# A change to a kernel

A Trainium2 kernel in raw Bass. Each change is traced through the code before it is run; then its result is given, and at the end why.

## The inputs

From the reference program:

~~~python
D_MODEL = 1024
BATCH = 1
SEQ = 512
DEPTH = 2
CTX_LEN = 256
GRID_W = 64
HEAD_DIM = 64
N_HEADS_A = (D_MODEL // 2) // HEAD_DIM
N_KV_A = N_HEADS_A // 4
GQA_GROUP = N_HEADS_A // N_KV_A
WINDOW = 128
BLOCK = 128
BAND = BLOCK + 2 * WINDOW
CONV_CH = D_MODEL // 4
CONV_W = 3
DIFF_DIM = 32
N_HEADS_C = (D_MODEL // 4) // (2 * DIFF_DIM)
N_EXPERTS = 16
EXPERT_FF = D_MODEL
CAPACITY_FACTOR = 2
ROPE_THETA = 10000.0
EPS = 1e-6
NEG_INF = -1e30
A_Q = N_HEADS_A * HEAD_DIM
A_KV = N_KV_A * HEAD_DIM
C_QK = N_HEADS_C * 2 * DIFF_DIM
C_V = N_HEADS_C * 2 * DIFF_DIM
PROJ_SPLITS = (A_Q, A_KV, A_KV, CONV_CH, CONV_CH, CONV_CH, C_QK, C_QK, C_V)
PROJ_DIM = A_Q + 2 * A_KV + 3 * CONV_CH + 2 * C_QK + C_V
MIX_DIM = A_Q + CONV_CH + C_V
kernel_name = 'hybrid_parallel_heads_ec_moe_dit'
_drawn_inputs = setup_inputs
def setup_inputs(seed: int = 0) -> dict:
    key = jax.random.key(seed)
    ks = jax.random.split(key, 20)
    D = D_MODEL
    f32 = jnp.float32
    def nrm(k, shape, s):
        return jax.random.normal(k, shape, f32) * s
    return {
        'x': nrm(ks[0], (BATCH, SEQ, D), 1.0),
        'c': nrm(ks[1], (BATCH, D), 1.0),
        'ctx': nrm(ks[2], (BATCH, CTX_LEN, D), 1.0),
        'c_ctx': nrm(ks[3], (D,), 1.0),
        'w_ada': nrm(ks[4], (DEPTH, D, 6 * D), 0.5 * D ** -0.5),
        'b_ada': nrm(ks[5], (DEPTH, 6 * D), 0.02),
        'norm1': 1.0 + nrm(ks[6], (DEPTH, D), 0.02),
        'norm2': 1.0 + nrm(ks[7], (DEPTH, D), 0.02),
        'w_in': nrm(ks[8], (DEPTH, D, PROJ_DIM), D ** -0.5),
        'w_out': nrm(ks[9], (DEPTH, MIX_DIM, D), MIX_DIM ** -0.5),
        'attn_sink': nrm(ks[10], (DEPTH, N_HEADS_A), 0.5),
        'conv_w': nrm(ks[11], (DEPTH, CONV_W, CONV_CH), CONV_W ** -0.5),
        'diff_lambda': nrm(ks[12], (DEPTH, 4, DIFF_DIM), 0.1),
        'diff_subln': 1.0 + nrm(ks[13], (DEPTH, 2 * DIFF_DIM), 0.02),
        'router': nrm(ks[14], (DEPTH, D, N_EXPERTS), D ** -0.5),
        'w_gate': nrm(ks[15], (DEPTH, N_EXPERTS, D, EXPERT_FF), D ** -0.5),
        'w_up': nrm(ks[16], (DEPTH, N_EXPERTS, D, EXPERT_FF), D ** -0.5),
        'w_down': nrm(ks[17], (DEPTH, N_EXPERTS, EXPERT_FF, D), EXPERT_FF ** -0.5),
        'norm_final': 1.0 + nrm(ks[18], (D,), 0.02),
    }
def setup_inputs(seed=0):
    import zlib
    import numpy as np
    out = dict(_drawn_inputs(seed))
    spreads = {}
    factors = {'norm1': 5.367,
     'norm2': 6.235,
     'attn_sink': 8.0,
     'diff_subln': 190.915,
     'norm_final': 23.819,
     'diff_lambda': 2.739}
    for name, (base, spread) in spreads.items():
        noise = np.random.default_rng([zlib.crc32(name.encode()), seed]).standard_normal(out[name].shape)
        drawn = base * np.exp(spread * noise) if base else spread * noise
        out[name] = __import__('jax').numpy.asarray(drawn.astype(out[name].dtype))
    for name, factor in factors.items():
        out[name] = (out[name] * factor).astype(out[name].dtype)
    return out
~~~

## The kernel

This version passes the check below. Parts that the changes do not touch are left out, as marked.

~~~python
import math
from contextlib import ExitStack
import numpy as np
import concourse.bass as bass
from concourse import mybir
F32 = mybir.dt.float32
F32R = mybir.dt.float32r
BF16 = mybir.dt.bfloat16
U32 = mybir.dt.uint32
ALU = mybir.AluOpType
ACT = mybir.ActivationFunctionType
AX_X = mybir.AxisListType.X
# ... lines 13 to 18 left out
RING = 12
SLOT = 2048
# ... lines 21 to 52 left out
def build_program(nc, x, ctx, w_ada, w_adat, w_ahead, c_rows, w_in, w_out, router, w_gate, w_up, w_down, norm_final, small_in, rope, numbers, out):
# ... lines 54 to 57 left out
    SEQ, CTX = x.shape[1], ctx.shape[1]
# ... lines 59 to 62 left out
    NE = router.shape[3]
# ... lines 64 to 74 left out
    UNITS_E = 12
# ... lines 76 to 82 left out
    silu_row = nc.dram_tensor("silu_rows", (2, D), F32, kind="Internal").ap()
    ring = sb("ring", [P, RING, SLOT])
    arena_at = nc.sbuf_base
    arena = sb("arena", [P, 25360 + SLOT])
    BIG = 7680
    def area(off, *dims):
        n = int(np.prod(dims))
        ap = arena[:, off:off + n]
        if len(dims) == 2:
            ap = ap.rearrange("p (a b) -> p a b", a=dims[0])
        return ap
    hT = area(0, 8, T)
    convo = area(6144, 2, T)
    products = area(6144, 3 * D // 2).bitcast(BF16).rearrange("p (a k) -> p a k", a=3)
    qT = area(BIG, 4, T)
    kTd = area(BIG + 3072, 2, T)
    v_sb = area(BIG + 4608, NB, P)
    qd = [area(BIG + 5376, 2, T), ring[:, 9, 0:2 * T].rearrange("p (c m) -> p c m", c=2)]
    vd_sb = area(BIG + 6912, NB, 256)
    kd = area(BIG + 8448, 4, T // 2)
    KEY_HALVES = [(0, 1, 4), (2, 3, 5)]
    NPROB = 6
    prob = [area(BIG + 9984 + 769 * n, 769) for n in range(NPROB)]
    PT = [area(BIG + 14598, 6, P), area(BIG + 15366, 6, P)]
    PT += [ring[:, 11, 768 * n:768 * n + 768].rearrange("p (a m) -> p a m", a=6) for n in range(2)]
    dout = ring[:, 10, 0:2 * T].rearrange("p (c m) -> p c m", c=2)
    WK = BIG + 14592
    ropet = area(WK, NX, 192)
    rtmp = area(WK + 768, 512)
    rq = [area(WK + 1280 + 512 * n, 512) for n in range(2)]
    kraw = area(WK + 2304, P)
    rk = [area(WK + 2432 + 2 * P * n, 2 * P) for n in range(2)]
    kprod = area(WK + 2944, P)
    PADX, PADC = SEQ + 2, CTX + 2
    upad = area(BIG + 16134, 2, PADX + PADC)
    n_x = [area(BIG + at, D) for at in (7424, 8448, 10240)]
    n_n = [area(BIG + 11264 + D * n, D) for n in range(2)]
    n_j = area(BIG + 5376, D)
    AHEAD = 2
    ahead = area(BIG + 9472, AHEAD * P)
    ahead_no = area(BIG + 9728, AHEAD * P)
    o_x = [area(BIG + D * n, D) for n in range(3)]
    o_n = [area(BIG + 3072 + D * n, D) for n in range(2)]
    o_h = [area(BIG + 5120 + D * n, 8, P) for n in range(2)]
    g1row = [area(BIG + 7168, D), area(BIG + 8192, D)]
    o_t = area(BIG + 9216, D)
    held = [area(8192 + D * t, D) for t in range(NX)]
    h_n = [area(BIG + 9216 - D * n, D) for n in range(2)]
    MOE1 = BIG + 5120
    onehot = area(BIG + 4608, NX * P)
    last_onehot = area(MOE1 + 1536, NX * P)
    last_yg = area(MOE1 + 512, 512)
    END_BANKS = [(6, 7), (5, 4), (0, 1), (3, 2)]
    xg = [area(BIG + 10240, D), area(MOE1 + 1536, D)]
    sg = [area(BIG + 12032, F), area(MOE1 + 2560, 512)]
    hrow = [area(BIG + 13056, F), sg[1]]
    yg = [area(BIG + 14080, D), area(MOE1 + 3072, 512)]
    work = [area(BIG + 16384, 2 * P), area(MOE1 + 2560, 2 * P)]
    g2row = [area(BIG + 16640, D), area(MOE1 + 3840, 512)]
    AHEAD_SLOTS = 2
    ahead_w = [area(BIG + 10240 + SLOT * n, 2, D) for n in range(AHEAD_SLOTS)]
    ahead_c = area(BIG + 14336, 2, D)
    ahead_p = [area(at, D).bitcast(BF16).rearrange("p (a k) -> p a k", a=2) for at in (BIG + 16640, BIG + 7424)]
    sqd = area(BIG + 8448, 2, T)
# ... lines 147 to 154 stand in the diff
    ident = sb("ident", [P, P])
    identb = sb("identb", [P, P], BF16)
    masks = sb("masks", [P, 2, P], BF16)
    halves = sb("halves", [P, 2])
    LISTS = 80
    sel = sb("sel", [P, NE])
    eps = sb("eps", [P, 1])
    small = sb("small", [P, SMALL])
    pack = small[:, 0:62]
    bcol = small[:, 62:158].rearrange("p (l k) -> p l k", l=DEPTH)
    sinkb = small[:, 158:SMALL]
    sinkp = sinkb.bitcast(BF16)
    sink_rest = arena[:, LAMBDAS:LAMBDAS + 16]
    sink_piece = arena[:, LAMBDAS + 16:LAMBDAS + 24].bitcast(BF16)
    cs = sb("cs", [P, KD, 32])
    modrow = sb("modrow", [P, 512])
    lgpart = [modrow[:, P * n:P * n + P] for n in range(2)]
    modsum = sb("modsum", [P, 4, 2])
    mod = sb("mod", [P, DEPTH, 48, 2])
    acol = sb("acol", [P, DEPTH, 2, KD, 2])
    base_row = cs[:, 0, :].rearrange("p (s e) -> p s e", s=2)
    sel_ctx = cs[:, 1, 0:NE]
    shift_prod = cs[:, 2:6, :].rearrange("p a b -> p (a b)").rearrange("p (k e) -> p k e", k=KD)
    shift_part = cs[:, 6, :]
    lamr = arena[:, 0:LAMBDAS]
    lamp = sb("lamp", [P, DEPTH, 2, DIFF])
    lam2 = sb("lam2", [P, DEPTH, 2])
    nlam = sb("nlam", [P, DEPTH])
    sublc = sb("sublc", [P, DEPTH])
    stat = sb("stat", [P, 3, NB])
    smx = sb("smx", [P, 3, 8])
    rout = sb("rout", [P, DEPTH, KD, 2 * NE])
    aff = sb("aff", [P, NB, NE])
    affm = sb("affm", [P, 2, NB])
    afft = sb("afft", [P, 2, 96])
    vals = sb("vals", [LISTS, CAPX])
    idx = sb("idx", [LISTS, CAPX], U32)
    vpad = sb("vpad", [LISTS, P])
    ipad = sb("ipad", [LISTS, P])
    high = sb("high", [P, 2 * NE])
    first = sb("first", [P, NE])
    apart = sb("apart", [P, NE])
    token = sb("token", [P, NE])
    spread = sb("spread", [P, 4])
    gT = sb("gT", [P, 2, NE])
    iT = sb("iT", [CAP, NE], U32)
    jT = sb("jT", [P, 2, NE], U32)
    gcur = sb("gcur", [P, 2])
    gidx = sb("gidx", [CAP, 1], U32)
    cidx = sb("cidx", [CAPC, 1], U32)
    sidx = sb("sidx", [P, 2], U32)
    rootx = sb("rootx", [P, 1])
    perch = sb("perch", [1, 5, 2])
    psum = es.enter_context(nc.psum_tensor("psum", [P, 4096], F32))
    def bank(b, n=512, off=0):
        return psum[:, b * 512 + off:b * 512 + off + n]
    units = []
    where = {}
    def plan(key, srcs):
        where[key] = len(units)
        units.extend(srcs)
    def ada_units(l, g):
        return [(w_ada[l, g, h], 4) for h in range(2)]
    def win_units(l):
        order = [0, 1, 2, 6, 7, 8, 3, 5, 4]
        return [(w_in[l, j], 8) for j in order]
    def wout_units(l):
        return [(w_out[l, h], 2) for h in range(4)]
    LONG_UNITS, LONG_SLOTS = w_adat.shape[1], 5
    AHEAD_UNITS = w_ahead.shape[1]
    assert 4 * HEAD_GROUPS == 2 * AHEAD_UNITS == 4 * NX
    LONG_CHUNK = 4 * HEAD_GROUPS
    LONG_CHUNKS = 2 * LONG_UNITS
    assert LONG_CHUNK + LONG_CHUNKS == 4 * GROUPS
    for g in range(HEAD_GROUPS):
        plan(("ada", 0, g), ada_units(0, g))
    for l in range(DEPTH):
        win_all = win_units(l)
        plan(("winA", l), win_all[0:3])
        plan(("winD", l), win_all[3:6])
        for tile in range(3):
            plan(("winC", l, tile), win_all[6 + tile:7 + tile])
        plan(("wout", l), wout_units(l))
        turn = RING + len(EXTRA[l])
        plan(("exp", l), [None for m in range(UNITS_E * NE) if m % turn < RING])
    ahead_sum = sem("ahead_sum")
    ahead_landed = [sem(f"ahead_landed{s}") for s in range(AHEAD_SLOTS)]
    s_ahead_c = sem("ahead_c_rows")
    long_sum = sem("long_sum")
    long_landed = [sem(f"long_landed{s}") for s in range(LONG_SLOTS)]
    s_crow = sem("c_rows_loaded")
    s_crs = sem("c_rows_silu")
    s_crd = sem("silu_row_stored")
    free = sem("ring_free")
    landed = [sem(f"ring_landed{s}") for s in range(RING)]
    extra_landed = [sem(f"extra_landed{s}") for s in range(EARLY[1] + len(LATE))]
# ... lines 251 to 257 stand in the diff
    def long_place(l, m):
        turn, u = divmod(m, TURN[l])
        u = place_in_turn(l, u)
        if u < RING:
            n = where[("exp", l)] + u
            return ring[:, n % RING, :], landed[n % RING], 16 * (n // RING + 1 + turn)
# ... lines 264 to 271 stand in the diff
    fgain = long_place(DEPTH - 1, FGAIN_UNIT)[0][:, 0:D]
    def spent(n):
        beside = UNITS_E * NE - len(range(where[("exp", 0)], where[("winA", 1)]))
        return n + beside * (n >= where[("winA", 1)])
    def slot(n, k):
        return ring[:, n % RING, :].rearrange("p (k m) -> p k m", k=k)
    def long_slot(l, j):
        return ring[:, (where[("winC", l, 0)] + j) % RING, :].rearrange("p (a k) -> p a k", a=2)
    def c_row(l, s):
        return long_slot(l, LONG_SLOTS)[:, s, :]
    def long_streams(l):
        return 2 if l < DEPTH - 1 else 1
    def long_loaded(l, u):
        before = sum(len(range(u % LONG_SLOTS, LONG_UNITS, LONG_SLOTS)) for j in range(l))
        return long_landed[u % LONG_SLOTS], 16 * (before + u // LONG_SLOTS + 1)
    def long_summed(l, units):
        return long_sum, sum(LONG_CHUNKS * long_streams(j) for j in range(l)) + 2 * units * long_streams(l)
    LONG_A = [(0, 0, 4, 4, 5, 8, 8, 8), (0, 2, 2, 3, 3, 3, 4, 4)]
    LONG_D = [(7, 5, 5, 5, 5, 0, 0), (3, 3, 3, 2, 0, 0, 0)]
    for l in range(DEPTH):
        assert sum(LONG_A[l]) + sum(LONG_D[l]) == LONG_CHUNKS * long_streams(l)
    def arrive(e, n):
        e.wait_ge(landed[n % RING], 16 * (n // RING + 1))
    s_const = sem("const_made")
    s_cload = sem("const_loaded")
    s_lamr = sem("lambdas_then_router_loaded")
    s_cs = sem("silu_ready")
    s_row = sem("ada_row")
    s_adaT = sem("ada_transposed")
    s_col = sem("ada_col")
    s_lamx = sem("lambda_sums")
    dch = sem("dve_chain")
    ach = sem("act_chain")
    pch = sem("pool_chain")
    s_norm = [sem("norm_scales1"), sem("norm_scales2")]
    s_lam = sem("lambda_ready")
    s_nf = sem("final_gain_loaded")
    s_num = sem("first_then_all_numbers_loaded")
    f_sum = sem("final_summed")
    last_lat = sem("last_latents_down")
    lat_yg = sem("last_latents_gated")
    ahead_mm = sem("ahead_rows_summed")
    ahead_x = sem("ahead_rows_complete")
    first_in = [sem(f"first_in{j}") for j in range(3)]
    first_tab = sem("first_rope_table")
    lead_in = [sem(f"lead_in{j}") for j in range(3)]
    f_rms = sem("final_rms")
    f_out = sem("final_scaled")
    s_end = sem("out_stored")
    chains = {"d": 0, "a": 0, "p": 0}
    def dlink(e, ins):
        chains["d"] += 1
        ins.then_inc(dch, 1)
        e.wait_ge(dch, chains["d"])
    def alink(e, ins):
        chains["a"] += 1
        ins.then_inc(ach, 1)
        e.wait_ge(ach, chains["a"])
    def plink(e, ins):
        chains["p"] += 1
        ins.then_inc(pch, 1)
        e.wait_ge(pch, chains["p"])
    def nq(l):
        return NB if l < DEPTH - 1 else NX
    class Step:
        pass
    def attention(l):
        steps = []
        for kind in "DW":
            for b in range(nq(l)):
                for n in range(HD):
# ... lines 343 to 346 left out
                    elif kind == "D":
# ... lines 348 to 386 left out
    def conv_plan(l):
# ... lines 388 to 390 left out
        plan = [(j, "main", ks) for j in range(6) for ks in (range(4), range(4, 8))]
        plan += [(j, "ctx", ks) for j in range(6) for ks in (range(4), range(4, 8))]
        for skipped in (14, 16):
            plan.insert(skipped, (None, None, range(0)))
        return plan
    def conv_piece(l, i):
        plan = conv_plan(l)
        return plan[i] if 0 <= i < len(plan) else (None, None, range(0))
# ... lines 399 to 415 left out
    def signals(l):
# ... lines 417 to 421 left out
        s |= dict.fromkeys("S nm exp".split(), 16 * n)
# ... lines 423 to 433 left out
        s |= dict(tab=16 * (l > 0), gx=gates, gxe=gates - 1, g2e=1, po=n - 1, gat=16 * NE, gc=NE)
# ... lines 435 to 444 left out
    class Layer:
        def __init__(self, l):
            self.base = {name: sum(SIGNALS[j][name] for j in range(l)) for name in stage_sem}
        def __getitem__(self, name):
            return stage_sem[name]
        def __call__(self, name, value):
            return stage_sem[name], value + self.base[name]
    LS = [Layer(l) for l in range(DEPTH)]
# ... lines 453 to 462 left out
    def lam_init(l):
        return 0.8 - 0.6 * math.exp(-0.3 * l)
# ... lines 465 to 470 left out
    def rows_landed(l, t):
        if t < 3:
            return (lead_in if l else first_in)[t], 16
        return LS[l](f"nx{t % 3}", 16 * (t // 3))
    def table_landed(l):
        return LS[l]("tab", 16) if l else (first_tab, 16)
    def done_a(l, t):
        return LS[l]("pa", t + 1) if t < NB - 1 else (free, spent(where[("winA", l)]) + 3)
    def done_b(l, t):
        return LS[l]("pb", t + 1) if t < NB - 1 else (free, spent(where[("winD", l)]) + 3)
    def conv_done(l, j, part):
        if part == "main":
            if l < DEPTH - 1:
                return LS[l]("cm", j + 1)
            if j % 2 == 0:
                return LS[l]("cm", j // 2 + 1)
        elif j % 2 == 0:
            return LS[l]("cx", j // 2 + 1)
        return free, spent(where[("winC", l, j // 2)]) + 1
    def done_o(l, t):
        return LS[l]("po", t + 1) if t < nq(l) - 1 else (free, spent(where[("wout", l)]) + 4)
    GATE0, UP, GATE, DOWN, DOWN_LAST = 0, 4, 8, 12, 8
# ... lines 493 to 495 left out
    def unit_no(l, e, m):
        return e * UNITS_E + (spent(where[("exp", l)]) + m)
# ... lines 498 to 506 left out
    def column(t, e):
        return t[:, e:e + 1] if isinstance(e, int) else t[:, bass.ds(e, 1)]
    ada_order = [(0, g) for g in range(HEAD_GROUPS)]
    block = es.enter_context(nc.Block())
    @block.sync
    def _(sp):
        def load(n):
            if n >= RING:
                sp.wait_ge(free, spent(n) - RING + 1)
            src, k = units[n]
            sp.dma_start(slot(n, k), src).then_inc(landed[n % RING], 16)
        def load_long_ada(l, u):
            if u >= LONG_SLOTS:
                sp.wait_ge(*long_summed(l, u - LONG_SLOTS + 1))
            sp.dma_start(long_slot(l, u % LONG_SLOTS), w_adat[l, u]).then_inc(long_landed[u % LONG_SLOTS], 16)
        def first_rows(t):
            sp.dma_start(n_x[t], x[0, toks(t), :]).then_inc(first_in[t], 16)
        n = 0
        sp.dma_start(small[:], small_in[:, 0:SMALL]).then_inc(s_cload, 16)
        for l in range(DEPTH):
            base = where[("exp", l)]
            while n < base:
                if n == 2:
                    first_rows(0)
                if l == 0 and n == where[("winA", 0)]:
                    first_rows(1)
                if l == 0 and n == where[("winA", 0)] + 2:
                    first_rows(2)
                if l == 0 and n == where[("winA", 0)] + 3:
                    sp.dma_start(ropet, rope).then_inc(first_tab, 16)
                if l and n == where[("winA", l)] + 3:
                    sp.wait_ge(*LS[l - 1]("sc", 16 * NE))
                    sp.wait_ge(*LS[l - 1]("sk", 16 * NE))
                    for j in range(AHEAD, 3):
                        sp.dma_start(n_x[j], res[toks(j), :]).then_inc(lead_in[j], 16)
                    for j in range(AHEAD, 3):
                        sp.wait_ge(*rows_landed(l, j))
                if n == where[("winD", l)]:
                    sp.wait_ge(free, spent(where[("winC", l, 0)] + LONG_SLOTS) - RING + 1)
                    if l == 0:
                        sp.dma_start(long_slot(l, LONG_SLOTS),
                                     c_rows.rearrange("(a s) k -> a s k", a=1).broadcast_to([P, 2, D])).then_inc(s_crow, 16)
                    else:
                        sp.wait_ge(s_crd, 16)
                        sp.dma_start(c_row(l, 0), silu_row[0:1, :].broadcast_to([P, D])).then_inc(s_crow, 16)
                    for u in range(2):
                        load_long_ada(l, u)
                if n == where[("winC", l, 0)]:
                    for u in range(2, LONG_UNITS):
                        load_long_ada(l, u)
                    sp.wait_ge(*long_summed(l, LONG_UNITS))
                    if l == 0:
                        sp.wait_ge(s_crd, 16)
                if l == DEPTH - 1 and n == where[("wout", l)] + 3:
                    sp.wait_ge(*LS[l]("S", 8 * nq(l)))
                load(n)
                n += 1
            wv = [w[l] for w in (w_gate, w_up, w_down)]
            sp.wait_ge(*LS[l]("AV", 6 * nq(l)))
            sp.wait_ge(*LS[l]("dnorm", SQUARE_CHUNKS))
            def load_long(which, expert, m0):
                for q in range(4):
                    m = m0 + q
                    dst, sem_of, _ = long_place(l, m)
                    if m < TURN[l] and place_in_turn(l, m) < RING:
                        sp.wait_ge(free, spent(base) + place_in_turn(l, m) + 1 - RING)
                    elif m >= TURN[l]:
                        sp.wait_ge(free, spent(base) + m + 1 - TURN[l])
                    if l < DEPTH - 1 and m == RING + EARLY[l] - 1:
                        sp.wait_ge(*LS[l]("gl", 16))
                    if m == RING + EARLY[l]:
# ... lines 578 to 584 stand in the diff
                            for j in range(2):
                                sp.wait_ge(*LS[l](f"stn{j}", 16 * len(range(j, nq(l), 2))))
                    if l == DEPTH - 1 and m == TURN[l] - 1:
                        for j in range(2):
                            sp.wait_ge(*LS[l](f"stn{j}", 16 * len(range(j, nq(l), 2))))
                    sp.dma_start(dst.rearrange("p (k n) -> p k n", k=2), wv[which][expert, q]).then_inc(sem_of, 16)
            m = 0
            for e in range(NE):
                for which, expert in expert_loads(l, e):
                    load_long(which, expert, m)
                    m += 4
            if l < DEPTH - 1:
                n = where[("winA", l + 1)]
        sp.wait_ge(free, spent(where[("exp", DEPTH - 1)]) + FGAIN_UNIT + 1)
        sp.wait_ge(*long_place(DEPTH - 1, UNITS_E * NE - 1)[1:])
        sp.dma_start(fgain, norm_final.rearrange("(a n) -> a n", a=1).broadcast_to([P, D])).then_inc(s_nf, 16)
        for t in range(NX):
            sp.wait_ge(f_out, t + 1)
            sp.dma_start(out[0, toks(t), :], held[t]).then_inc(s_end, 16)
        sp.wait_ge(s_end, 16 * NX)
    @block.gpsimd
    def _(pool):
        pool.memset(ident[:], 0.0)
        pool.memset(identb[:], 0.0)
        pool.memset(masks[:], 0.0)
        pool.memset(sel[:], 0.0)
        pool.memset(eps[:], EPS)
        pool.memset(cs[:], 0.0)
        pool.memset(vpad[:], 0.0)
        pool.memset(rout[:], 0.0)
        pool.memset(perch[:], 0.0)
        pool.memset(afft[:], -1.0)
        plink(pool, pool.memset(ipad[:], 0.0))
        for t in (ident, identb):
            pool.affine_select(out=t[:], in_=t[:], compare_op=ALU.not_equal, fill=1.0, base=0,
                               pattern=[[-1, P]], channel_multiplier=1)
        pool.affine_select(out=masks[:, 0, :], in_=masks[:, 0, :], compare_op=ALU.is_ge, fill=MASKED, base=0,
                           pattern=[[1, P]], channel_multiplier=-1)
        pool.affine_select(out=masks[:, 1, :], in_=masks[:, 1, :], compare_op=ALU.is_ge, fill=MASKED, base=0,
                           pattern=[[-1, P]], channel_multiplier=1)
        plink(pool, pool.affine_select(out=sel[:], in_=sel[:], compare_op=ALU.not_equal, fill=1.0, base=0,
                                       pattern=[[-1, NE]], channel_multiplier=1))
        plink(pool, pool.affine_select(out=sel[:], in_=sel[:], compare_op=ALU.not_equal, fill=1.0, base=-32,
                                       pattern=[[-1, NE]], channel_multiplier=1))
        plink(pool, pool.affine_select(out=sel[:], in_=sel[:], compare_op=ALU.not_equal, fill=1.0, base=-64,
                                       pattern=[[-1, NE]], channel_multiplier=1))
        pool.affine_select(out=sel[:], in_=sel[:], compare_op=ALU.not_equal, fill=1.0, base=-96,
                           pattern=[[-1, NE]], channel_multiplier=1).then_inc(s_const, 1)
        for l in range(DEPTH):
            L = LS[l]
            def rows(b):
                if l == 0:
                    return x[0, toks(b), :] if b < NX else ctx[0, (b - NX) * P:(b - NX + 1) * P, :]
                return res[toks(b), :]
            if l:
                pool.wait_ge(*LS[l - 1]("sc", 16 * NE))
                pool.wait_ge(*LS[l - 1]("sk", 16 * NE))
            for t in range(NB):
                if t >= 3:
                    pool.wait_ge(*L("xn", t - 2))
                if t == 3 and l == 0:
                    pool.wait_ge(landed[(where[("winA", 0)] + 2) % RING], 16)
                if t >= 3:
# ... lines 648 to 715 left out
            def gather():
                pool.indirect_dma_start(out=xg[l][0:n_tok, :], out_offset=None, in_=xnd,
                                        in_offset=bass.IndirectOffsetOnAxis(ap=gidx[0:n_tok, 0:1], axis=0)
                                        ).then_inc(L["gat"], 16)
            if l < DEPTH - 1:
# ... lines 721 to 723 left out
                pool.indirect_dma_start(out=xg[l][CAPX:CAP, :], out_offset=None, in_=xnd,
                                        in_offset=bass.IndirectOffsetOnAxis(ap=cidx[:, 0:1], axis=0)
                                        ).then_inc(L["gat"], 16)
# ... lines 727 to 729 left out
            pool.wait_ge(*L("gat", 16))
# ... lines 731 to 733 left out
            if l == DEPTH - 1:
                with pool.Fori(0, NE - 2) as e:
                    pool.wait_ge(*L("gat", e * 16 + 32))
# ... lines 737 to 758 left out
            with pool.Fori(0, NE - 2) as e:
                pool.wait_ge(*L("gat", e * 16 + 32))
# ... lines 761 to 793 left out
    def _(act):
# ... lines 795 to 802 left out
        for l in range(DEPTH):
            L = LS[l]
# ... lines 805 to 877 left out
            def exponent(st, x):
# ... lines 879 to 885 left out
                act.activation(p, scored(st, x), ACT.Exp,
                               bias=smx[:, 0, u % 8:u % 8 + 1], accum_out=smx[:, 1, u % 8:u % 8 + 1]
                               ).then_inc(L["exp"], 1)
            for i in range(len(steps) + 2):
                j, part, ks = conv_piece(l, i - 1)
                if ends(ks) and j < 2:
                    act.wait_ge(*conv_done(l, j, part))
                    at, n = (1, SEQ) if part == "main" else (PADX + 1, CTX)
                    act.activation(upad[:, j, at:at + n], bank(6, n), ACT.Copy).then_inc(L["ce"], 1)
# ... lines 895 to 897 left out
                if i >= 2:
# ... lines 899 to 902 left out
                    for x, buf in enumerate(st.pt):
                        at, n = turned_at(st, x), len(st.blocks)
                        ins = act.activation(PT[buf][:, 0:n, :],
                                             psum[:, at:at + n * P].rearrange("p (a m) -> p a m", a=n), ACT.Copy)
# ... lines 907 to 957 left out
            def silu(e, units_done):
                act.wait_ge(free, units_done)
                act.activation(sg[l][:, 0:n_col], psum[:, 1024:1024 + n_col], ACT.Silu).then_inc(L["silu"], 1)
            for e, _ in body_experts(act):
                silu(e, unit_no(l, e, UP) if isinstance(e, int) and e == 0
                     else unit_no(l, e, GATE + 4 - UNITS_E))
            silu(NE - 1, unit_no(l, NE - 1, GATE + 4 - UNITS_E))
# ... lines 965 to 971 left out
    def _(pe):
# ... lines 973 to 979 left out
        def ada_mm(gi, at=0):
# ... lines 981 to 983 left out
            for h in range(2):
                n = where[("ada", l, g)] + h
                arrive(pe, n)
                for j in range(4):
                    ins = mm(psum[32 * j:32 * j + 32, at:at + 512], cs[:, 4 * h + j, :], slot(n, 4)[:, j, :], start=h == 0,
                             stop=h == 1)
                ins.then_inc(free, 1)
# ... lines 991 to 999 left out
        def turn_block(l, t):
            pe.wait_ge(*LS[l]("xn", t + 1))
            for k in range(KD):
                ins = tr(bank(k // 4, P, (k % 4) * P), n_n[t % 2][:, k * P:(k + 1) * P], ident[:])
            ins.then_inc(LS[l]["nt"], 1)
# ... lines 1005 to 1012 left out
        for l in range(DEPTH):
            L = LS[l]
            last = l == DEPTH - 1
            for i in range(NB + 2):
# ... lines 1017 to 1024 left out
                if 1 <= i <= NB:
# ... lines 1026 to 1031 left out
                    for j in range(3):
# ... lines 1033 to 1040 left out
                        if t == (NX if last and j < 2 else NB) - 1:
                            ins.then_inc(free, 1)
                        elif j == 2:
# ... lines 1044 to 1046 left out
                if i >= 2:
# ... lines 1048 to 1052 left out
                    if t >= 1:
                        if not (last and t >= NX):
                            pe.wait_ge(*L("ke", t))
                        elif t > NX:
# ... lines 1057 to 1064 left out
            for i in range(NB + 1):
                if i < NB:
# ... lines 1067 to 1072 left out
                    for j in range(3):
# ... lines 1074 to 1081 left out
                        if t == (NX if last and j < 1 else NB) - 1:
                            ins.then_inc(free, 1)
                        elif j == 2:
# ... lines 1085 to 1103 left out
            def scores(st):
                if st.i >= 2 and apart(st):
                    pe.wait_ge(*L("exp", 2 * st.i - 2))
                elif st.i:
                    pe.wait_ge(*L("exp", 2 * st.i))
# ... lines 1109 to 1126 left out
                for at, n, k0 in pieces:
                    for x in range(2):
                        s0 = scores_at(st, x) + at
                        rows = slice(64 * x, 64 * x + 64)
                        mm(psum[:, s0:s0 + n], qT[rows, st.n, toks(st.b)], kTd[rows, st.n // 2, k0:k0 + n], start=True,
                           stop=at == 0)
                for x in range(2):
# ... lines 1134 to 1137 left out
                    elif near and st.b == 0:
                        mm(psum[:, s0 + 384:s0 + 512], identb[:], masks[:, 1, :], start=False, stop=True)
                    elif near:
# ... lines 1141 to 1144 left out
            def beside(i):
                j, part, ks = conv_piece(l, i)
                if part:
# ... lines 1148 to 1156 left out
                    if ends(ks):
                        if cc and part == ("main" if last else "ctx"):
                            ins.then_inc(free, 1)
                        else:
                            ins.then_inc(L["cm" if part == "main" else "cx"], 1)
            def turn(st):
# ... lines 1163 to 1167 left out
                for x in range(len(st.pt)):
                    at = turned_at(st, x)
                    for m in range(len(st.blocks)):
                        ins = tr(psum[:, at + m * P:at + (m + 1) * P], prob[(2 * st.i + x) % NPROB][:, m * P:(m + 1) * P],
# ... lines 1172 to 1210 left out
            for i in range(len(steps) + 3):
# ... lines 1212 to 1216 left out
                if i == len(steps) + 1:
                    pe.wait_ge(*L("exp", 2 * len(steps)))
                    first_gates(0, range(0, 4))
                if 2 <= i < len(steps) + 2:
                    turn(steps[i - 2])
# ... lines 1222 to 1248 left out
            def mixed_rows(t, ks):
                for k in ks:
# ... lines 1251 to 1257 left out
                    if t == nq(l) - 1 and k % 2 == 1:
                        ins.then_inc(free, 1)
# ... lines 1260 to 1295 left out
            def slots_across(g):
                pe.wait_ge(*L("pad", g + 1))
                for r0 in list_groups(l)[g][2]:
                    at = across_at(l, r0)
                    mm(psum[:, at:at + NE], vpad[r0:r0 + NE, :], sel[r0:r0 + NE, :], start=True, stop=True)
                    ins = mm(psum[:, at + NE:at + 2 * NE], ipad[r0:r0 + NE, :], sel[r0:r0 + NE, :], start=True, stop=True)
# ... lines 1302 to 1350 left out
            def turn_rows(e):
                pe.wait_ge(*L("gat", e * 16 + 16))
# ... lines 1353 to 1356 left out
            def product(e, m0, b, lhs, lhs_c, between=None):
                for q in range(4):
                    if q == 2 and between:
                        between(e)
                    weights, sem_of, value = long_place(l, UNITS_E * e + m0 + q)
# ... lines 1362 to 1366 left out
                            for n in range(2):
                                ins = mm(psum[64 * n:64 * n + 64, b * 512:(b + 1) * 512], lhs(k),
                                         w[:, n * 512:(n + 1) * 512], start=k == 0, stop=k == KD - 1)
                        else:
                            for n in range(2):
                                for g in range(2):
                                    r0 = 64 * n + 32 * g
                                    ins = mm(psum[r0:r0 + 32, b * 512:(b + 1) * 512], lhs(k)[:, 32 * g:32 * g + 32],
                                             w[:, n * 512:(n + 1) * 512], start=k == 0, stop=k == KD - 1)
                            for j in range(4):
                                ins = mm(psum[32 * j:32 * j + 32, (b + 1) * 512:(b + 1) * 512 + 256], lhs_c(k),
                                         w[:, j * 256:(j + 1) * 256], start=k == 0, stop=k == KD - 1)
                    ins.then_inc(free, 1)
            def turn_gated(e):
                pe.wait_ge(*L("he", e + 1))
                for f in range(4 if last else 6):
                    ins = tr(bank(0, P, f * P), hrow[l][:, f * P:(f + 1) * P], ident[:])
                ins.then_inc(L["th"], 1)
            def latent_in(par):
                return lambda k: xs[l][par][:, k, 0:CAPX]
            def context_in(par):
                return lambda k: xs[l][par][:, k, CAPX:CAP]
            def latent_mid(k):
                return hTs[l][:, k % 4, 64 * (k // 4):64 * (k // 4) + 64]
            def context_mid(k):
                return hTs[l][:, 4 + k % 2, 32 * (k // 2):32 * (k // 2) + 32]
            def part_of(e, m0, b, lhs, latents, before=None):
                for q in range(4):
                    weights, sem_of, value = long_place(l, UNITS_E * e + m0 + q)
                    pe.wait_ge(sem_of, value)
                    for kk in range(2):
                        k = 2 * q + kk
                        if before:
                            before(k)
                        w = weights[:, kk * D:(kk + 1) * D]
                        for j in range(4):
                            r0, n, g = 32 * j, j // 2, j % 2
                            if latents:
                                ins = mm(psum[r0:r0 + 32, b * 512:(b + 1) * 512], lhs(k)[:, 32 * g:32 * g + 32],
                                         w[:, n * 512:(n + 1) * 512], start=k == 0, stop=k == KD - 1)
                            else:
                                ins = mm(psum[r0:r0 + 32, (b + 1) * 512:(b + 1) * 512 + 256], lhs(k),
                                         w[:, j * 256:(j + 1) * 256], start=k == 0, stop=k == KD - 1)
                    if not latents:
                        ins.then_inc(free, 1)
                return ins
            def turn_context():
                pe.wait_ge(*L("gat", 16))
                for k in range(KD):
                    ins = tr(bank(0, CAPC, k * P + CAPX), xg[l][CAPX:CAP, k * P:(k + 1) * P], ident[CAPX:CAP, CAPX:CAP])
                ins.then_inc(L["xt"], 1)
            if last:
                mm(bank(0, NE), ident[:], sel[:], start=True, stop=True).then_inc(L["sa"], 1)
                kept_busy(5, 4)
                turn_rows(0)
                kept_busy(5, 1)
                pe.wait_ge(*L("xs", 1))
                product(0, GATE0, 2, latent_in(0), context_in(0))
            else:
                kept_busy(4, 1)
                pe.wait_ge(*L("xsl", 1))
                part_of(0, GATE0, 2, latent_in(0), True, lambda k: turn_lists(1) if k == 2 else None)
                part_of(0, UP, 4, latent_in(0), True,
                        lambda k: slots_across(1) if k == 1 else turn_context() if k == 7 else None)
# ... lines 1431 to 1438 stand in the diff
                for blk in (2 * part, 2 * part + 1):
                    for h in range(2):
                        half = slice(64 * h, 64 * h + 64)
                        ins = mm(bank(sums_at(blk, h)), onehot[half, blk * P:(blk + 1) * P], yg[l][half, 0:512],
                                 start=True, stop=True)
                ins.then_inc(L["sa"], 1)
            def end_sum(blk, h, rows, ones, start, stop):
                half = slice(64 * h, 64 * h + 64)
                return mm(bank(END_BANKS[blk][h]), ones[half, blk * P:(blk + 1) * P], rows[half, 0:512], start=start,
                          stop=stop)
            def one_before_begun(e):
                pe.wait_ge(*L("yg", e))
                pe.wait_ge(*L("ad", 2 * (NE - 2)))
                for blk in range(NX):
                    end_sum(blk, END_BANKS[blk].index(2 * (END_BANKS[blk][0] // 2) + 1), yg[l], onehot, True, False)
            for e, par in body_experts(pe, written_out=True):
                if e or last:
                    turn_rows(e + 1)
                    with_sums = last and e
                    product(e, UP, 4, latent_in(par), context_in(par),
                            (lambda e: to_tokens(e - 1, 0)) if with_sums else None)
                    if with_sums:
                        to_tokens(e - 1, 1)
                pe.wait_ge(*L("xs", e + 2))
                pe.wait_ge(*L("silu", e + 1))
                product(e, GATE, 2, latent_in(1 - par), context_in(1 - par), turn_gated)
                pe.wait_ge(*L("hs", e + 1))
                product(e, DOWN, 6, latent_mid, context_mid)
            e = NE - 1
            if last:
                product(e, UP, 4, latent_in(1), context_in(1))
                one_before_begun(e)
                turn_gated(e)
            else:
                part_of(e, UP, 4, latent_in(1), True).then_inc(L["xtl"], 1)
                part_of(e, UP, 4, context_in(1), False)
                pe.wait_ge(*L("xsl", 2))
                for f in range(4):
                    ins = tr(bank(0, P, f * P), hrow[l][:, f * P:(f + 1) * P], ident[:])
                ins.then_inc(L["xtl"], 1)
                pe.wait_ge(*L("he", e + 1))
                for f in range(4, 6):
                    ins = tr(bank(0, P, f * P), hrow[l][:, f * P:(f + 1) * P], ident[:])
                ins.then_inc(L["th"], 1)
                pe.wait_ge(*L("xsl", 3))
            if last:
                pe.wait_ge(*L("he", e + 1))
                end_sum(0, 0, yg[l], onehot, True, False)
                end_sum(1, 1, yg[l], onehot, True, False)
                pe.wait_ge(*L("hs", e + 1))
                end_sum(2, 0, yg[l], onehot, True, False)
                product(e, DOWN_LAST, 2, latent_mid, context_mid)
                pe.wait_ge(*L("yg", e + 1))
                for blk in range(NX):
                    for h in (0, 1):
                        if END_BANKS[blk][h] == 2:
                            end_sum(blk, h, yg[l], onehot, True, False)
                        ins = end_sum(blk, h, last_yg, last_onehot, False, True)
                    ins.then_inc(L["sa"], 1)
                continue
            def rows_ahead(k):
                blk = k // 2 + AHEAD - 4
                if k % 2 or blk < 0:
                    return
# ... lines 1503 to 1508 left out
            part_of(e, DOWN_LAST, 6, latent_mid, True).then_inc(last_lat, 1)
            pe.wait_ge(*L("hs", e + 1))
            part_of(e, DOWN_LAST, 6, context_mid, False, rows_ahead)
    @block.vector
    def _(dve):
# ... lines 1514 to 1542 left out
        def ada_row(gi, b=0):
# ... lines 1544 to 1546 left out
            dve.wait_ge(free, where[("ada", l, g)] + 2)
# ... lines 1548 to 1596 left out
        def normed(l, t):
            L = LS[l]
# ... lines 1599 to 1619 left out
        for l in range(DEPTH):
            L = LS[l]
# ... lines 1622 to 1663 left out
            for i in range(NB + 1):
# ... lines 1665 to 1678 left out
                if i >= 1:
                    t = i - 1
                    dve.wait_ge(*L("tb", t + 1))
                    h, at = key_place(t)
                    heads = kd[HEAD * h:HEAD * h + HEAD, :, at:at + P].rearrange("p (a x) m -> p x a m", x=2)
# ... lines 1684 to 1742 left out
            for i in range(len(steps) + 4):
# ... lines 1744 to 1748 left out
                if 1 <= i <= len(steps):
# ... lines 1750 to 1752 left out
                    dve.wait_ge(*L("exp", 2 * st.i + 2))
# ... lines 1754 to 1925 left out
            def gated(e, units_done):
                if last and isinstance(e, int) and e == 0:
                    dve.wait_ge(*L("stn1", 16 * len(range(1, nq(l), 2))))
                dve.wait_ge(free, units_done)
# ... lines 1930 to 1935 left out
            def rows_out(e, units_done):
# ... lines 1937 to 1939 left out
                elif last:
# ... lines 1941 to 1950 left out
                dve.wait_ge(free, units_done)
# ... lines 1952 to 1994 left out
            for e, par in body_experts(dve):
                first_one = isinstance(e, int) and e == 0
                if not first_one:
                    rows_out(e - 1, unit_no(l, e, DOWN + 4 - UNITS_E))
# ... lines 1999 to 2001 left out
                gated(e, unit_no(l, e, UP + 4))
# ... lines 2003 to 2006 left out
            if last:
                rows_out(e - 1, unit_no(l, e, DOWN + 4 - UNITS_E))
                gated(e, unit_no(l, e, UP + 4))
                hidden_out(e)
            else:
                rows_out(e - 1, unit_no(l, e, DOWN + 4 - UNITS_E))
# ... lines 2013 to 2015 left out
                dve.wait_ge(free, unit_no(l, e, UP + 4))
# ... lines 2017 to 2037 left out
            dve.wait_ge(free, unit_no(l, e, DOWN_LAST + 4))
            stt(yg[l][:, 512:768], bank(7, 256), gcur[:, 1:2], g2row[l][:, 512:768], ALU.mult, ALU.mult
                ).then_inc(L["yg"], 1)
        def final_sum(t):
            dve.wait_ge(*LS[-1]("sa", 2 * (NE - 2) + 1 + t + 1))
# ... lines 2043 to 2049 left out
        dve.wait_ge(*LS[-1]("ad", 2 * (NE - 2)))
# ... lines 2051 to 2091 left out
~~~

## The check

Each version is built for the chip and then run in the instruction-level simulator with its race detector on. The run must end, and the outputs must be finite and agree with the reference within bounds. A version can fail by a data race, a semaphore race, a deadlock, NaN or inf, wrong values, a read of memory that it has not written, or a refusal by the build. The simulator fills memory that was never written with NaN and refuses most reads of bytes that still belong to an earlier tile.

## Change 1, to the kernel above

~~~diff
--- before.py
+++ after.py
@@ -147,8 +147,8 @@
     xs = [[area(BIG + 5120 + 8 * CAP * n, 8, CAP) for n in range(2)], [area(MOE1 + 8 * CAPX * n, 8, CAPX) for n in range(2)]]
     hTs = [area(BIG + 5120 + 16 * CAP, 6, P), area(MOE1 + 16 * CAPX, 4, P)]
     LATE = [SLOT * n for n in range(6)]
-    EXTRA = [LATE, [BIG + 11536 + SLOT * n for n in range(4)] + LATE[0:4] + [BIG + 9488]]
-    EARLY = [0, 4]
+    EXTRA = [[BIG + 11536 + SLOT * 3] + LATE, [BIG + 11536 + SLOT * n for n in range(4)] + LATE[0:4] + [BIG + 9488]]
+    EARLY = [1, 4]
     UNDER_HT = 3
     assert UNDER_HT * SLOT == 8 * T
     assert DEPTH == 2
@@ -251,7 +251,7 @@
     TURN = [RING + len(x) for x in EXTRA]
     FIRST_IN_RING = 8
     def place_in_turn(l, u):
-        if l == 0 or not FIRST_IN_RING <= u < RING + EARLY[l]:
+        if not FIRST_IN_RING <= u < RING + EARLY[l]:
             return u
         u -= FIRST_IN_RING
         return RING + u if u < EARLY[l] else FIRST_IN_RING + u - EARLY[l]
@@ -264,8 +264,10 @@
         x = u - RING
         at = EXTRA[l][x]
         if l == 0:
-            return arena[:, at:at + SLOT], extra_landed[EARLY[1] + x], 16 * (turn + 1)
-        loads = len(range(RING + x - EARLY[1], UNITS_E * NE, TURN[0])) if x >= EARLY[1] else 0
+            return arena[:, at:at + SLOT], extra_landed[EARLY[1] + x - 1], 16 * (turn + 1)
+        loads = len(range(RING + x - EARLY[1] + 1, UNITS_E * NE, TURN[0])) if x >= EARLY[1] else 0
+        if x == EARLY[1] - 1:
+            loads = len(range(FIRST_IN_RING, UNITS_E * NE, TURN[0]))
         return arena[:, at:at + SLOT], extra_landed[x], 16 * (turn + 1 + loads)
     spare = [long_place(DEPTH - 1, UNITS_E * (NE - 2) + 9 + n)[0][:, 0:D] for n in range(2)]
     FGAIN_UNIT = UNITS_E * (NE - 2) + 8
@@ -578,7 +580,7 @@
                         sp.wait_ge(free, spent(where[("wout", l)]) + 4)
                     if m == RING + EARLY[l] + UNDER_HT:
                         if l < DEPTH - 1:
-                            sp.wait_ge(*LS[l]("gat", 32))
+                            sp.wait_ge(*LS[l]("gat", 16))
                             sp.wait_ge(*LS[l]("ot", nq(l)))
                             for j in range(3):
                                 sp.wait_ge(*LS[l](f"stx{j}", 16 * len(range(j, nq(l), 3))))
@@ -1431,8 +1433,8 @@
                 pe.wait_ge(*L("xs", 1))
                 pe.wait_ge(*L("ri", 2))
                 part_of(0, GATE0, 2, context_in(0), False)
+                part_of(0, UP, 4, context_in(0), False)
                 turn_rows(1)
-                part_of(0, UP, 4, context_in(0), False)
             def to_tokens(e, part):
                 pe.wait_ge(*L("yg", e + 1))
                 pe.wait_ge(*L("ad", 2 * e + part))
~~~

### Trace

1. The diff, hunk by hunk.
 - `EXTRA[0]` gains a first entry `BIG + 11536 + SLOT * 3`, and `EARLY[0]` goes from 0 to 1. This touches arena columns, `TURN[0]`, the planned unit count and `extra_landed`.
 - `place_in_turn` now also permutes layer 0.
 - `long_place`: layer 0 uses `extra_landed[EARLY[1] + x - 1]`, and layer 1 counts earlier loads anew for x >= 4 and x == 3.
 - SP: the wait before the late arena slots drops from `gat` 32 to 16.
 - PE: `part_of(0, UP, 4, context_in(0), False)` now precedes `turn_rows(1)` in layer 0.

2. New arena slot: 7680 + 11536 + 6144 = 25360, up to 27408. The arena has 25360 + 2048 = 27408 columns, so it fits exactly. Layer 0 neighbours: `upad` starts at 23814 and holds 2 * (514 + 258) = 1544, so it ends at 25358; `g2row[0]` ends at 25344. No printed layer-0 buffer enters the slot. Closed for space.

3. Does the permutation stay a bijection? For layer 0, u = 8 gives place 12 (extra 0). u = 9..12 give 8..11. u = 13..18 stay. The 19 places are each used once, and `TURN[0]` = 12 + 7 = 19.

4. Semaphore counts. Layer 0 x = 0 uses `extra_landed[3]` and x = 1..6 use 4..9, within the 10 allocated. Layer 1 x = 3 adds `len(range(8, 192, 19))`, which are the loads m = 8, 27, ..., 179. Layer 1 x = 4 adds range(13, 192, 19), and layer 0 m = 13 is x = 1, semaphore 4. x = 8 adds range(17, ...), and m = 17 is x = 5, semaphore 8. The values agree.

5. `gat` 16 and the moved transpose. After the move, `turn_rows(1)`, which needs `gat` 32, still precedes the loop. The late slots reach from 0 to 12288, while `xg[0]` starts at 17920, so a gather still in flight does not touch them. The context product runs after `xs` 1 and `ri` 2, as before. No fault follows from the printed lines.

6. How many ring positions does layer 0's expert plan take? The line is `plan(("exp", l), [None for m in range(UNITS_E * NE) if m % turn < RING])`, with UNITS_E * NE = 192. Before, turn = 18 and 192 = 10 * 18 + 12, giving 120 + 12 = 132 positions. Now turn = 19 and 192 = 10 * 19 + 2, giving 122. Every later `where` moves back by 10, and modulo 12 that moves every layer-1 ring slot. Does anything name ring slots by fixed number?

7. It does: `qd` has `ring[:, 9, ...]`, `dout` is `ring[:, 10, ...]`, and two entries of `PT` are in `ring[:, 11, ...]`. These live through attention.

8. Layer 0 positions: HEAD_GROUPS = NX = 4, so ada is n = 0..7, winA 8..10, winD 11..13, winC 14..16, wout 17..20, and exp starts at 21. The wout slots are 5, 6, 7, 8, and the long slots are 2..6 with the c rows in 7. Slots 9, 10 and 11 stay clear until the expert loads, which wait for `AV`. Unchanged.

9. Layer 1 before the change: winA = 21 + 132 = 153, slots 9, 10, 11. winD is 0, 1, 2 and winC is 3, 4, 5. Long slots are 3..7 with the c row in 8. wout is 6, 7, 8, 9. Only wout's last unit meets a fixed slot, namely 9. The printed line `if l == DEPTH - 1 and n == where[("wout", l)] + 3:` waits for `S` at `8 * nq(l)`, all the scores, before that one load. Slots 10 and 11 belong to the first expert units, behind `AV`.

10. Layer 1 after the change: winA = 143, slots 11, 0, 1. winD 146..148 is slots 2, 3, 4. winC 149..151 is slots 5, 6, 7. Long slots are 5..9 with the c row in 10. wout 152..155 is slots 8, 9, 10, 11. Exp starts at 156, slot 0.

11. Trace SP there. At `n == where[("winC", l, 0)]` the loop `for u in range(2, LONG_UNITS)` loads u = 4 into slot (149 + 4) % 12 = 9. For u < LONG_SLOTS there is no `long_summed` wait, and the earlier wait `spent(where[("winC", l, 0)] + LONG_SLOTS) - RING + 1` = 154 + 70 - 11 = 213 only says that layer 0's units are consumed. So the row weights of w_adat go into the columns of `qd[1]`, while the vector engine makes the layer-1 differential queries and TensorE later reads them. u = 9 and 14 load slot 9 again, waiting only for `long_sum`.

12. Next wout. Its second unit, n = 153, goes to slot 9 by `load(n)`, with `sp.wait_ge(free, spent(n) - RING + 1)` = 223 - 11 = 212, which layer 0's experts already reach (21 + 192 = 213). No `S` wait stands before it, since that guard is only at `where + 3`. n = 154 goes to slot 10, `dout`, with a free wait of 213, again without attention. n = 155 goes to slot 11, where PT buffers are; it waits for `S` only, which means scores done, not that the transposed probabilities have been read.

13. Could program order on SP close this? SP must pass the winC loads (their free waits are met by layer-0 and early layer-1 units) and then runs wout loads ahead. `long_summed(l, LONG_UNITS)` holds SP until the vector sums of the ada rows end, and `LONG_A`/`LONG_D` place those within passes A and D, before the attention steps finish. Nothing orders the wout load after the reads of `qd[1]`, nor after writes and reads of `dout`. The lines that write `qd[1]` and `dout` are left out, but the existing `S` wait before the slot-9 load shows that layer 1's scores use the slot. The Trainium skill's DMA page gives the completion semaphore as the ordering between a DMA and a later one that depends on it; here no wait orders the loads into slots 9 and 10 after layer 1's attention uses.

14. Does a deadlock come first? The free counts are reached: n = 153 replaces n = 141, m = 190, which needs 21 + 191 = 212, exactly the wait. The last `S` wait needs nothing of wout. No cycle appears.

15. Weighing: the extra slot, its semaphores and the moved gather wait are sound. The planned count falling from 132 to 122 rotates layer 1's ring by two, so DMA writes land in slots 9, 10 and 11 while attention holds them. The detector should report unordered accesses to SBUF; wrong values would follow, but later. The forecast is a data race.

Verdict before the run: it fails with a data race (chance of passing: 4 in 100).

### Result

The version failed with a data race.

~~~text
RaceCondition: Single-core race (core 0)
WRITE(ring) without proper synchronization with prior op WRITE(ring) that updates long_landed4 to 96, but this WRITE only waited on long_landed4 >= 80. The prior op is SDMA packets on HWDGE queue of SP (qSPDynamicHW) engines 0,1,2,3,4,5,6,7,8,9,10,11,12,13,14,15 (#257 on engine 0).
Prior Instruction I-549 :  SP DMACopy wait:S[long_sum]>=84 out=[dt.float32@ring_set+18432:[[24576, 128], [1, 2048]]] in=[dt.float32@in_w_adat_set+7864320:[[2048, 128], [1, 2048]]] queue=qSPDynamicHW mode=Copy oob_is_err=True cce_op=AluOpType.bypass single_packet=False ant_dge_precooked=True  update:S[long_landed4]+=16
Current Instruction I-2133 : ACT Activation out=[dt.float32@ring_set+18432:[[24576, 64], [768, 2], [1, 128]]] in=[dt.float32@psum_set+265216:[[4096, 64], [1, 256]], 0, 0.1767766952966369, 0] func=ActivationFunctionType.Copy 
~~~

## Trying a fix

Steps 10 and 11 found it: `ring_set+18432` is column 9 * 2048, slot 9; `long_landed4` at 96 is layer 1's w_adat unit 14, while ACT, having waited only for 80, writes there, inside `qd[1]`. Layer 1 must start on slot 9 again.

~~~diff
--- before.py
+++ after.py
@@ -237,5 +237,6 @@
         plan(("wout", l), wout_units(l))
         turn = RING + len(EXTRA[l])
-        plan(("exp", l), [None for m in range(UNITS_E * NE) if m % turn < RING])
+        in_ring = len([m for m in range(UNITS_E * NE) if m % turn < RING])
+        plan(("exp", l), [None] * (RING * ((in_ring + RING - 1) // RING)))
     ahead_sum = sem("ahead_sum")
     ahead_landed = [sem(f"ahead_landed{s}") for s in range(AHEAD_SLOTS)]
@@ -251,4 +252,9 @@
     TURN = [RING + len(x) for x in EXTRA]
     FIRST_IN_RING = 8
+    PART_TURN = UNITS_E * NE % TURN[0]
+    assert PART_TURN <= RING
+    def ring_loads(n):
+        past = n - where[("winA", 1)]
+        return n // RING + 1 - int(past >= 0 and past % RING >= PART_TURN)
     def place_in_turn(l, u):
         if not FIRST_IN_RING <= u < RING + EARLY[l]:
@@ -261,5 +267,5 @@
         if u < RING:
             n = where[("exp", l)] + u
-            return ring[:, n % RING, :], landed[n % RING], 16 * (n // RING + 1 + turn)
+            return ring[:, n % RING, :], landed[n % RING], 16 * (ring_loads(n) + turn)
         x = u - RING
         at = EXTRA[l][x]
@@ -294,5 +300,5 @@
         assert sum(LONG_A[l]) + sum(LONG_D[l]) == LONG_CHUNKS * long_streams(l)
     def arrive(e, n):
-        e.wait_ge(landed[n % RING], 16 * (n // RING + 1))
+        e.wait_ge(landed[n % RING], 16 * ring_loads(n))
     s_const = sem("const_made")
     s_cload = sem("const_loaded")
@@ -515,5 +521,6 @@
         def load(n):
             if n >= RING:
-                sp.wait_ge(free, spent(n) - RING + 1)
+                back = PART_TURN if 0 <= n - where[("winA", 1)] < PART_TURN else RING
+                sp.wait_ge(free, spent(n) - back + 1)
             src, k = units[n]
             sp.dma_start(slot(n, k), src).then_inc(landed[n % RING], 16)
~~~

Rounding 122 to 132 positions restores winA at 153, slot 9, and keeps slots 9 to 11 as before. Ten unloaded positions make `landed` one count lower on slots 11 and 0 to 8, which `ring_loads` subtracts. Units 190 and 191 now precede loads 153 and 154, so these wait for `free` 212 and 213. Counts recounted this way agree; left-out uses of `landed`, or a second race behind the weaker `gat` wait, remain the risk. Chance of passing: 77 in 100.

The patched version passed the check.

The run confirms both the restored rotation and the altered `landed` and `free` counts (the patched version was not run on a chip). The patch cures the fault and keeps every hunk of the change. It gives up an overlap: layer 1's first load waits for `free` 212, and SP's later loads queue behind it. "Layer 1 must start on slot 9" is too strong: `qd`, `dout` and `PT` could move per layer.

## Why change 1 failed

`slot` and `long_slot` place a unit at its position modulo `RING`, while `qd`, `dout` and `PT` name ring columns outright. Neither `free` nor `long_sum` counts attention's use of those buffers. Before the change only the rotation kept layer 1's long slots and its c row off them.

A chip could give wrong values (not run): the DMA page of the Trainium skill gives the completion semaphore as the ordering, so weights may land over queries or queries over weights.

The trace in hindsight. Step 6's recount to 122 and step 11's "u = 9 and 14 load slot 9 again" decided it. Step 11's "the vector engine makes the layer-1 differential queries" is false for the reported write: I-2133 is an ACT Activation; that line was left out, so it was a guess. Step 9's "all the scores" is false: `S` counts `16 * n`, so `8 * nq(l)` is half, with D steps first in `for kind in "DW"`; step 12's "it waits for `S` only, which means scores done" repeats it and leaves out that load's own wait for `free` 214. Step 8's "Slots 9, 10 and 11 stay clear until the expert loads" is false: by its own positions layer 0's `winA` units 9 and 10 and `winD` unit 11 load into them. Step 9's "Only wout's last unit meets a fixed slot" is false too, since it has just put layer 1's `winA` in slots 9, 10 and 11. Step 13's "and early layer-1 units" is false: the `winC` loads wait for `free` 208 to 210, and layer 0 alone reaches 213. Step 12's `wout` loads into slots 9, 10 and 11 were not reported; in the patched version they return to slots 6..9. Step 5's finding of no fault in `gat` 16 is borne out in the simulator by the patched version, which keeps that wait.

To carry over. When a change alters how many positions a shared ring plan takes, recompute the slots of all later units modulo the ring size and compare them with every buffer that names a ring slot by fixed number. Where two meet, look for a wait that orders their uses.
